# A change to a kernel

A Trainium2 kernel in raw Bass. Each change is traced through the code before it is run; then its result is given, and at the end why.

## The inputs

From the reference program:

~~~python
D_MODEL = 1024
BATCH = 1
SEQ = 256
DEPTH = 2
N_MIXERS = 2
N_EVEN = (DEPTH + 1) // 2
N_ODD = DEPTH // 2
N_MOD = 6
POOL_WINDOWS = (2, 4, 8, 16)
N_POOL_GROUPS = len(POOL_WINDOWS)
POOL_GROUP_DIM = D_MODEL // N_POOL_GROUPS
N_HEADS = 8
HEAD_DIM = D_MODEL // (2 * N_HEADS)
V_HEAD_DIM = 2 * HEAD_DIM
LAMBDA_VEC_INIT_STD = 0.1
N_BUCKETS = 32
MAX_DISTANCE = 128
Q_BLOCK = 128
D_FF = ((8 * D_MODEL // 3 + 255) // 256) * 256
N_EXPERTS = 8
TOP_K = 2
D_FF_EXPERT = 7 * D_MODEL // 2
EPS = 1e-6
kernel_name = "hybrid_pool_diffattn_moe_trunk"
_drawn_inputs = setup_inputs
def setup_inputs(seed: int = 0) -> dict:
    key = jax.random.key(seed)
    ks = jax.random.split(key, 17)
    f32 = jnp.float32
    D = D_MODEL
    nrm = lambda k, shape, fan_in: jax.random.normal(k, shape, f32) * (fan_in ** -0.5)
    return {
        "x": jax.random.normal(ks[0], (BATCH, SEQ, D), f32),
        "c": jax.random.normal(ks[1], (BATCH, D), f32),
        "w_mod": nrm(ks[2], (DEPTH, D, N_MOD * D), D) * 0.5,
        "b_mod": 0.01 * jax.random.normal(ks[3], (DEPTH, N_MOD * D), f32),
        "norm_g": 1.0 + 0.05 * jax.random.normal(ks[4], (DEPTH, 4, D), f32),
        "pool_w": nrm(ks[5], (N_EVEN, N_POOL_GROUPS, POOL_GROUP_DIM, POOL_GROUP_DIM), POOL_GROUP_DIM),
        "pool_scale": 1.0 + 0.1 * jax.random.normal(ks[6], (N_EVEN, D), f32),
        "w_qkv": nrm(ks[7], (N_ODD, D, 3 * D), D),
        "w_o": nrm(ks[8], (N_ODD, D, D), D),
        "subln_g": 1.0 + 0.05 * jax.random.normal(ks[9], (N_ODD, V_HEAD_DIM), f32),
        "lambda_vecs": LAMBDA_VEC_INIT_STD * jax.random.normal(ks[10], (N_ODD, 4, HEAD_DIM), f32),
        "rel_bias": 0.5 * jax.random.normal(ks[11], (N_BUCKETS, N_HEADS), f32),
        "ffn_w_gu": nrm(ks[12], (N_EVEN, D, 2 * D_FF), D),
        "ffn_w_down": nrm(ks[13], (N_EVEN, D_FF, D), D_FF),
        "w_router": nrm(ks[14], (N_ODD, D, N_EXPERTS), D),
        "moe_w_gu": nrm(ks[15], (N_ODD, N_EXPERTS, D, 2 * D_FF_EXPERT), D),
        "moe_w_down": nrm(ks[16], (N_ODD, N_EXPERTS, D_FF_EXPERT, D), D_FF_EXPERT),
    }
def setup_inputs(seed=0):
    import zlib
    import numpy as np
    out = dict(_drawn_inputs(seed))
    spreads = {}
    factors = {}
    for name, (base, spread) in spreads.items():
        noise = np.random.default_rng([zlib.crc32(name.encode()), seed]).standard_normal(out[name].shape)
        drawn = base * np.exp(spread * noise) if base else spread * noise
        out[name] = __import__('jax').numpy.asarray(drawn.astype(out[name].dtype))
    for name, factor in factors.items():
        out[name] = (out[name] * factor).astype(out[name].dtype)
    return out
~~~

## The kernel

This version passes the check below. Parts that the changes do not touch are left out, as marked.

~~~python
import math
from contextlib import ExitStack
import numpy as np
import concourse.bass as bass
from concourse import mybir
from concourse.alu_op_type import AluOpType as ALU
ACT = mybir.ActivationFunctionType
AX_X = mybir.AxisListType.X
F32 = mybir.dt.float32
F32R = mybir.dt.float32r
BF16 = mybir.dt.bfloat16
I32 = mybir.dt.int32
U32 = mybir.dt.uint32
P = 128
D = 1024
S = 256
T = S // P
# ... lines 18 to 30 left out
RAW = 6
SPL = 3
UNIT = 2048
# ... lines 34 to 40 left out
HEAD = [(1, 0), (1, 1), (1, 2), (1, 3), (0, 0), (0, 1), (2, 0), (0, 2), (2, 1), (0, 3), (2, 2), (2, 3),
# ... lines 42 to 58 left out
MIX_ORDER = (1, 0)
# ... lines 60 to 81 left out
ROW = [[0, 1, 2, 3, 4, 5], [6, 0, 1, 2, 3, 4]]
# ... lines 83 to 127 left out
def build_trunk(nc, x, c, w_mod, b_mod, norm_g, pool_w, pool_scale, w_qkv, w_o, subln_g, lambda_vecs,
# ... lines 129 to 135 left out
    with ExitStack() as ctx:
        def sb(name, shape, dt=F32):
            return ctx.enter_context(nc.sbuf_tensor(name, shape, dt))
        def sem(name):
            return ctx.enter_context(nc.semaphore(name))
# ... lines 141 to 143 left out
        raw = sb("raw", [P, RAW, UNIT])
# ... lines 145 to 148 left out
        xs = sb("xs", [P, T, D])
        hs = sb("hs", [P, T, D])
# ... lines 151 to 169 left out
        rstd = sb("rstd", [P, 16])
# ... lines 171 to 185 left out
        ident, ones, before, slots = (consts[:, i, :] for i in range(4))
# ... lines 187 to 228 left out
        halves = rows[:, :, :].rearrange("p r d -> p (r d)")
        ring = [raw[:, (R_MOE + i) % RAW, :] for i in range(RAW)] + [halves[:, 5 * D:7 * D]]
        for i in range(SPL):
            ring += [ring_w[:, h * SPL + (Q_WO + i) % SPL, :] for h in range(2)]
        ring += [halves[:, 0:2 * D], halves[:, 2 * D:4 * D], scr[:, 0:2 * D]]
# ... lines 234 to 246 left out
        wide_src = tmp[0:1, 0:2 * D]
# ... lines 248 to 250 left out
        moe_out = scr[:, 2048:4096].rearrange("p (t d) -> p t d", t=T)
# ... lines 252 to 255 left out
        hg = hs[:, 0, 0:256 * GROUPS]
# ... lines 257 to 268 left out
        def head_slot(r):
# ... lines 270 to 272 left out
            return raw[:, r % RAW, :], raw_loaded[r % RAW], raw_loads(r)
# ... lines 274 to 277 left out
        def scattered_ps(t, half):
            b0, b1 = SCATTER_BANK[t][2 * half:2 * half + 2]
            return ps[:, b0:b1 + 1, 0:256]
        def by_quarter(x):
            return x.rearrange("p (q d) -> p q d", q=2)
# ... lines 283 to 300 left out
        consts_loaded = sem("consts_loaded")
        more_consts_loaded = sem("more_consts_loaded")
        pool_loaded = [sem(f"pool_loaded{i}") for i in range(2)]
        small_loaded = sem("small_loaded")
        lam_loaded = sem("lam_loaded")
# ... lines 306 to 315 stand in the diff
        first_hi = sem("first_hi")
        first_lo = sem("first_lo")
        mcol_loaded = sem("mcol_loaded")
        cols_ps = sem("cols_ps")
        cols_ready = sem("cols_ready")
# ... lines 321 to 333 left out
        gated = sem("gated")
        scaled = sem("scaled")
        scale_folded = sem("scale_folded")
        ss_ready = sem("ss_ready")
        half_ready = sem("half_ready")
        half_ps = sem("half_ps")
        y_half = sem("y_half")
# ... lines 341 to 344 left out
        rstd_ready = sem("rstd_ready")
# ... lines 346 to 414 left out
        e_sg = sem("e_sg")
        e_act = sem("e_act")
        e_turned = sem("e_turned")
        y_ps = sem("y_ps")
# ... lines 419 to 424 stand in the diff
        sum_done = sem("sum_done")
        stored = sem("stored")
        ring_loaded = [raw_loaded[(R_MOE + i) % RAW] for i in range(RAW)] + slot_loaded
        def loads_at(m):
# ... lines 429 to 432 left out
        def _(sp):
            def load(r, rounds, halves):
                if 3 <= r < RAW + WIDE:
                    _, landed, n = head_slot(r - 3)
                    sp.wait_ge(landed, n)
                if RAW + WIDE <= r < R_FFN + RAW:
                    u = r - RAW - WIDE if r < 2 * RAW + WIDE else r - RAW
                    if HEAD[u][0] == 2:
                        sp.wait_ge(gate_done, u + 1 - summed(u))
                    else:
                        sp.wait_ge(head_done, summed(u))
                if r >= R_FFN + RAW:
                    sp.wait_ge(unit_done, finished(r - RAW))
                dst, landed, _ = head_slot(r)
                for view, src in halves(dst):
                    sp.dma_start(view, src).then_inc(landed, 16)
            def mod_unit(l, g, pair):
                def halves(dst):
                    for kk in range(2):
                        yield (dst[:, kk * D:(kk + 1) * D],
                               w_mod[l].rearrange("(p k) f -> p k f", k=KC)[:, pair * 2 + kk, g * D:(g + 1) * D])
                return halves
            def gu_unit(w, width, chunk, kh):
                def halves(dst):
                    v = dst.rearrange("p (k g j) -> p k g j", k=4, g=2)
                    src = w.rearrange("(k p) f -> p k f", p=P)
                    for g in range(2):
                        yield v[:, :, g, :], src[:, kh * 4:kh * 4 + 4, bass.ds(chunk * FC + g * width, FC)]
                return halves
            def down_unit(w, chunk):
                def halves(dst):
                    for j in range(2):
                        yield dst[:, j * D:(j + 1) * D], w[bass.ds((chunk * 2 + j) * P, P), :]
                return halves
            def col_unit(w, col, kh):
                def halves(dst):
                    v = dst.rearrange("p (k j) -> p k j", k=4)
                    src = w.rearrange("(k p) f -> p k f", p=P)
                    for i in range(2):
                        yield v[:, 2 * i:2 * i + 2, :], src[:, kh * 4 + 2 * i:kh * 4 + 2 * i + 2, col:col + 512]
                return halves
            sp.dma_start(silu_c[:, :], c.rearrange("a (p k) -> (a p) k", k=KC)).then_inc(c_loaded, 16)
            for r, (g, pair) in enumerate(HEAD):
                load(r, 0, mod_unit(0, g, pair))
                if r == 1:
                    sp.dma_start(pool_band, pool_in.rearrange("p (g s) -> p g s", g=4)).then_inc(pool_loaded[0], 16)
                    sp.dma_start(xs[:, :, :], x[0].rearrange("(t p) d -> p t d", p=P)).then_inc(x_loaded, 16)
                if r == 3:
                    sp.dma_start(poolw, pool_w[0].rearrange("g (c p) e -> p g c e", p=P)).then_inc(pool_loaded[1], 16)
# ... lines 482 to 498 left out
            def experts(ps_no):
                u0 = ps_no * NE * EXPERT_UNITS
                def unit(m, e, later, last, src):
                    i = m % RING
                    if ps_no == 0 and m < RING and not last:
                        if i < RAW:
                            sp.wait_ge(unit_done, finished(R_MOE + i - RAW))
                        elif i == RAW:
                            sp.wait_ge(unit_used, Q_WO + 1)
                        elif i < RAW + 1 + 2 * SPL:
                            sp.wait_ge(unit_used, Q_WO + 2 + (i - RAW - 1) // 2)
                        elif i == RAW + 1 + 2 * SPL:
                            sp.wait_ge(gated, 2 * T + 2)
                        elif i == RAW + 2 + 2 * SPL:
                            sp.wait_ge(h_ready, 4 * T)
                        else:
                            sp.wait_ge(lg_ps, 2)
                    if ps_no or m >= RING or later:
                        sp.wait_ge(unit_used, Q_MOE + u0 + m - RING + 1 + EXPERT_UNITS * e)
                    sp.dma_start(ring[i], src).then_inc(ring_loaded[i], 16)
# ... lines 519 to 544 left out
                else:
                    with sp.Fori(0, NE - 1) as e:
                        expert(e, False)
                over = None
                if ps_no == 0:
                    sp.wait_ge(route_ready, 1)
                    over = sp.value_load(flag[0:1, 0:1], min_val=0, max_val=1)
                expert(NE - 1, True)
                return over
            over = experts(0)
            with sp.If(over > 0):
# ... lines 556 to 564 stand in the diff
        @block.gpsimd
        def _(pool):
            pool.dma_start(mcol[0:6 * KC, :], b_mod[0, :].rearrange("(r j) -> r j", j=P)).then_inc(mcol_loaded, 16)
            for i in range(3):
                pool.dma_start(mcol[(6 + i) * KC:(7 + i) * KC, :],
                               norm_g[i // 2, 2 * (i % 2), :].rearrange("(r j) -> r j", j=P)).then_inc(mcol_loaded, 16)
# ... lines 571 to 578 stand in the diff
            pool.memset(bias_row[:, S:S + P], NEG).then_inc(dist_ready, 1)
            pool.memset(minus_half[:, :], -0.5).then_inc(half_ready, 1)
            pool.memset(rows[:, 5, :], 0.0).then_inc(rows_zeroed, 1)
            pool.memset(zeros[:, :], 0.0).then_inc(zeros_ready, 1)
            pool.wait_ge(rows_zeroed, 2)
            pool.dma_start(rows[0:1, 5, :], b_mod[0:1, 5 * D:6 * D]).then_inc(bmod_loaded[1], 16)
            def next_gain(i, before):
                pool.wait_ge(row_done, done_rank(*before))
                pool.dma_start(gain[:, i % 2, :], norm_g[i // 4, i % 4, :].partition_broadcast(P)).then_inc(gain_loaded[i % 2], 16)
            def inverse_roots(i, col):
                for t in range(T):
                    cc = 4 * i + col + t
                    pool.wait_ge(ss_ready, cc + 1)
                    if cc in IN_HALVES:
                        pool.tensor_scalar(ss[:, cc:cc + 1], ss[:, cc:cc + 1], ss_half[:, cc - Y1[0]:cc - Y1[0] + 1], EPS,
                                           ALU.add, ALU.add).then_inc(ms_ready, 1)
                    else:
                        pool.tensor_scalar(ss[:, cc:cc + 1], ss[:, cc:cc + 1], EPS, None, ALU.add).then_inc(ms_ready, 1)
                    pool.wait_ge(ms_ready, cc + 1)
                    pool.tensor_tensor(rstd[:, cc:cc + 1], ss[:, cc:cc + 1], minus_half[:, 0:1], ALU.pow).then_inc(rstd_ready, 1)
# ... lines 599 to 626 left out
            for i in range(4):
                pool.wait_ge(f_ahi, i + 3)
                part = slice(32 * i, 32 * i + 32)
                pool.dma_start(bias_rows[part].rearrange("q h k -> q (h k)"),
# ... lines 631 to 642 left out
            pool.dma_start(gain[:, 0, :], norm_g[1, 2, :].partition_broadcast(P)).then_inc(gain_loaded[0], 16)
# ... lines 644 to 649 left out
            pool.memset(moe_out, 0.0).then_inc(moe_cleared, 1)
            pool.wait_ge(moe_cleared, 3)
            for acc in acc_dram:
                pool.dma_start(acc[0:S, :].rearrange("(t p) d -> p t d", p=P), moe_out).then_inc(acc_cleared, 16)
                pool.dma_start(acc[S:S + P, :], moe_out[:, 0, :]).then_inc(acc_cleared, 16)
# ... lines 655 to 657 left out
            pool.dma_start(h_dram.rearrange("(t p) d -> p t d", p=P), hs[:, :, :]).then_inc(h_stored, 16)
            pool.wait_ge(h_stored, 16)
            pool.wait_ge(acc_cleared, 32 * ROUNDS)
            def experts(ps_no):
# ... lines 662 to 703 left out
                dst = moe_out
                if ps_no:
                    pool.wait_ge(g_turned, j0 + NE - 1)
                    dst = hs[:, :, :]
                pool.dma_start(dst, acc_dram[ps_no][0:S, :].rearrange("(t p) d -> p t d", p=P)).then_inc(acc_loaded, 16)
                return over
            over = experts(0)
# ... lines 711 to 717 stand in the diff
                act.wait_ge(raw_loaded[r % RAW], raw_loads(r) + 32 * rounds)
                if q >= SPL - 1:
                    act.wait_ge(unit_used, max(q - SPL + 1, 1) + qo)
                act.activation(whi[:, q % SPL, :], raw[:, r % RAW, :], ACT.Copy).then_inc(hi_ready, 1)
            def square_x(i, t):
# ... lines 723 to 726 left out
                act.activation(ysb[:, t, :], xs[:, t, :], ACT.Square, scale=D ** -0.5,
                               accum_out=ss[:, 4 * i + t:4 * i + t + 1]).then_inc(ss_ready, 1)
            def normalize_tile(i, t):
                act.wait_ge(rstd_ready, 4 * i + t + 1)
                act.activation(hs[:, t, :], xs[:, t, :], ACT.Copy, scale=rstd[:, 4 * i + t:4 * i + t + 1]).then_inc(h_ready, 1)
            def square_mixed(t):
                i = MIX_ORDER.index(t)
                act.wait_ge(mix_ps, i + 1)
                act.activation(hs[:, t, :].rearrange("p (h d) -> p h d", h=2), ps[:, 4 + 2 * t:6 + 2 * t, :],
                               ACT.Square, scale=D ** -0.5, accum_out=ss[:, 2 + i:3 + i]).then_inc(ss_ready, 1)
# ... lines 737 to 748 left out
            act.activation(bias_row[:, 0:S], ps[0:NH, 5, 0:S], ACT.Copy, scale=HD ** 0.5).then_inc(dist_ready, 1)
            def copy_wide(i, b, dst):
                act.wait_ge(wide_ps, i + 1)
                act.copy(dst.rearrange("p (h d) -> p h d", h=2), ps[:, b:b + 2, :]).then_inc(wide_ready, 1)
# ... lines 753 to 759 left out
            for b in range(4):
                act.wait_ge(pooled_ps, b + 1)
                for k in (2 * b, 2 * b + 1):
                    act.activation(pooled_t[:, k, :], ps[:, 4 + b, (k % 2) * S:(k % 2) * S + S], ACT.Copy,
                                   scale=modc[:, 0, k:k + 1]).then_inc(pooled_ready, 1)
# ... lines 765 to 776 left out
            def first_high(k):
                u, kk = divmod(k, 4)
                act.wait_ge(raw_loaded[(R_FFN + u) % RAW], raw_loads(R_FFN + u))
                part = slice(512 * kk, 512 * kk + 512)
                act.activation(whi[:, u, part], raw[:, (R_FFN + u) % RAW, part], ACT.Copy).then_inc(hi_ready if kk == 3 else first_hi, 1)
# ... lines 782 to 806 left out
            def modulate_tile(t, b):
                act.wait_ge(ht_ps, 4 + 2 * t + b + 1)
                for k0 in (4 * b, 4 * b + 2):
                    for k in (k0, k0 + 1):
                        act.activation(hv3[:, k, t * P:t * P + P], ps[:, 4 + 2 * t + b, (k % 4) * P:(k % 4) * P + P], ACT.Identity,
                                       scale=modc[:, 0, k:k + 1], bias=modc[:, 1, k:k + 1]).then_inc(ht_v, 1)
# ... lines 813 to 815 left out
            def square_down_half(t):
                act.wait_ge(half_ps, t + 1)
                act.activation(hs[:, t, 0:512], ps[:, 4 + 2 * t, :], ACT.Square, scale=D ** -0.5,
                               accum_out=ss_half[:, Y1[t] - Y1[0]:Y1[t] - Y1[0] + 1]).then_inc(y_half, 1)
            def square_down(t):
# ... lines 821 to 824 left out
                act.activation(hs[:, t, 512:D], ps[:, 5 + 2 * t, :], ACT.Square, scale=D ** -0.5,
                               accum_out=ss[:, Y1[t]:Y1[t] + 1]).then_inc(ss_ready, 1)
            def square_residual(t):
                act.wait_ge(tile_half, 3 * t + 2)
                act.activation(ysb[:, t, 0:512], xs[:, t, 0:512], ACT.Square, scale=D ** -0.5,
                               accum_out=ss_half[:, X2[t] - Y1[0]:X2[t] - Y1[0] + 1])
                act.wait_ge(x_done, T + t + 1)
                act.activation(ysb[:, t, 512:D], xs[:, t, 512:D], ACT.Square, scale=D ** -0.5,
                               accum_out=ss[:, X2[t]:X2[t] + 1]).then_inc(ss_ready, 1)
# ... lines 834 to 843 left out
            act.wait_ge(ss_ready, 4 * 2 + T)
# ... lines 845 to 847 left out
            def qkv_out(g):
                act.wait_ge(unit_used, Q_QKV + 2 * g + 2)
                b = 4 + 2 * (g % 2) if g else 0
                src = ps[:, b:b + 2, :]
                c = QKV_ORDER[g]
                if c < 4:
                    dst = qk_t[:, 4 * c:4 * c + 4, :].rearrange("p (b m) s -> p b (m s)", b=2)
                else:
                    dst = vs[:, :, (c - 4) * 512:(c - 3) * 512]
                act.copy(dst, src).then_inc(qkv_ready, 1)
# ... lines 858 to 865 left out
            def project_high(u):
# ... lines 867 to 869 left out
                act.activation(o_hi[u], raw[:, (R_WO + u) % RAW, :], ACT.Copy).then_inc(hi_ready, 1)
# ... lines 871 to 873 left out
            def exps(h):
                act.wait_ge(sc_max, h + 1)
                a, st = att_s[h % 3], stat[:, h % 4]
                for cc in range(2):
                    for t in range(T):
                        k0, k1 = (0, P) if t == 0 else (P, P + S)
                        act.activation(a[:, cc, k0:k1], a[:, cc, k0:k1], ACT.Exp, scale=HD ** -0.5,
                                       bias=st[:, 0, 2 * cc + t:2 * cc + t + 1],
                                       accum_out=st[:, 1, 2 * cc + t:2 * cc + t + 1]).then_inc(sc_exp, 1)
# ... lines 883 to 887 left out
            def o_copy(h):
                act.wait_ge(o_ps, h + 1)
                for t in range(T):
                    act.activation(hs[:, t, h * P:h * P + P], ps[:, VALUE_BANK[h], t * P:t * P + P], ACT.Copy,
                                   scale=stat[:, h % 4, 2, t:t + 1]).then_inc(o_ready, 1)
# ... lines 893 to 910 left out
            def turned_heads(b):
                act.wait_ge(ot_ps, b + 1)
                act.activation(thi[:, 512 * b:512 * b + 512], turned_bank(b), ACT.Copy, scale=subln[:, 1:2]).then_inc(ot_hi, 1)
# ... lines 914 to 922 left out
            def square_projected():
                act.wait_ge(wo_ps, 1)
                act.activation(hs[:, 0, :].rearrange("p (h d) -> p h d", h=2), ps[:, 4:6, :],
                               ACT.Square, scale=D ** -0.5, accum_out=ss[:, Y2[0]:Y2[0] + 1]).then_inc(ss_ready, 1)
            def square_sum():
                act.wait_ge(x_done, T * 2 + 1)
                act.activation(ysb[:, 0, :], xs[:, 0, :], ACT.Square, scale=D ** -0.5,
                               accum_out=ss[:, X3[0]:X3[0] + 1]).then_inc(ss_ready, 1)
            def square_projected_halves():
                act.wait_ge(unit_used, Q_MOE - 1)
                act.activation(hs[:, 1, 0:512], ps[:, 6, :], ACT.Square, scale=D ** -0.5,
                               accum_out=ss_half[:, Y2[1] - Y1[0]:Y2[1] - Y1[0] + 1]).then_inc(y_half, 1)
                act.wait_ge(unit_used, Q_MOE)
                act.activation(hs[:, 1, 512:D], ps[:, 7, :], ACT.Square, scale=D ** -0.5,
                               accum_out=ss[:, Y2[1]:Y2[1] + 1]).then_inc(ss_ready, 1)
            def square_sum_halves():
                act.wait_ge(tile_half, 3 * T + 2)
                act.activation(ysb[:, 1, 0:512], xs[:, 1, 0:512], ACT.Square, scale=D ** -0.5,
                               accum_out=ss_half[:, X3[1] - Y1[0]:X3[1] - Y1[0] + 1])
                act.wait_ge(x_done, T * 2 + 2)
                act.activation(ysb[:, 1, 512:D], xs[:, 1, 512:D], ACT.Square, scale=D ** -0.5,
                               accum_out=ss[:, X3[1]:X3[1] + 1]).then_inc(ss_ready, 1)
# ... lines 945 to 947 left out
            def parts_copied(i, src):
                act.wait_ge(shift_turned_ps, i + 2)
                act.copy((parts[0], parts[2], parts[1])[i], src).then_inc(shift_turned, 1)
# ... lines 951 to 971 left out
            def experts(ps_no):
# ... lines 973 to 982 left out
                def expert(e, first, last):
# ... lines 984 to 989 left out
                    if not last:
                        act.wait_ge(plan_moved, 2 * (b0 + e + 1))
                        act.wait_ge(unit_used, q0 + EXPERT_UNITS * (e + 1) + PRE)
                        for g in range(2):
                            ins = act.activation(y_rows[:, 256 * g:256 * g + 256], ps[:, 6, 256 * g:256 * g + 256], ACT.Copy,
                                                 scale=slot_gate[:, g:g + 1])
# ... lines 996 to 1016 left out
                return over
            over = experts(0)
            with act.If(over > 0):
                for ps_no in range(1, ROUNDS):
                    experts(ps_no)
            for t in range(T):
                act.wait_ge(sum_done, 2 * t + 1)
                act.activation(by_quarter(hs[:, t, 0:512]), scattered_ps(t, 0), ACT.Square, scale=D ** -0.5,
                               accum_out=ss_half[:, 14 + t - Y1[0]:15 + t - Y1[0]]).then_inc(y_half, 1)
# ... lines 1026 to 1032 stand in the diff
            links = [0]
            def link(ins):
                links[0] += 1
                ins.then_inc(link_s, 1)
                dve.wait_ge(link_s, links[0])
            def low(r, q, rounds=0, qo=0):
                dve.wait_ge(hi_ready, q + 1 + qo)
                dve.tensor_tensor(wlo[:, q % SPL, :], raw[:, r % RAW, :], whi[:, q % SPL, :].bitcast(F32),
                                  ALU.subtract).then_inc(unit_done, 1)
            def low_from(dst, src, hi_part, sem_out):
                dve.tensor_tensor(dst, src, hi_part.bitcast(F32), ALU.subtract).then_inc(sem_out, 1)
            def gemv_unit(r, l, g, cols, n, rounds=0, ro=0, no=0):
# ... lines 1045 to 1048 left out
                dve.scalar_tensor_tensor(row, raw[:, r % RAW, 0:D], cols(0), row, ALU.mult, ALU.add).then_inc(gemv, 1)
                dve.wait_ge(gemv, n + 1 + no)
                dve.scalar_tensor_tensor(row, raw[:, r % RAW, D:2 * D], cols(1), row, ALU.mult, ALU.add).then_inc(unit_done, 1)
# ... lines 1052 to 1054 left out
            def gate_unit(pair):
                src, landed, n = head_slot(HEAD.index((2, pair)))
# ... lines 1057 to 1062 left out
                link(dve.scalar_tensor_tensor(row, src[:, 0:D], silu_c[:, 2 * pair:2 * pair + 1], row, ALU.mult, ALU.add))
                dve.scalar_tensor_tensor(row, src[:, D:2 * D], silu_c[:, 2 * pair + 1:2 * pair + 2], row,
                                         ALU.mult, ALU.add).then_inc(gate_done, 1)
            def finish_rows(l, groups):
                for g in groups:
                    dve.wait_ge(row_ps, row_rank(l, g))
                    b = ROW_BANK[l][g]
                    src = ps[:, b:b + 2, :]
                    row = rows[:, ROW[l][g], :].rearrange("p (h d) -> p h d", h=2)
                    i = 4 * l + ROW_GAIN[g]
                    gv = gain[:, i % 2, :].rearrange("p (h d) -> p h d", h=2)
# ... lines 1074 to 1077 left out
                    if g % 3 == 1:
                        dve.scalar_tensor_tensor(row, src, 1.0, gv, ALU.add, ALU.mult).then_inc(row_done, 1)
                    else:
                        dve.tensor_tensor(row, src, gv, ALU.mult).then_inc(row_done, 1)
            def inverse_root(i, col):
                cc = 4 * i + col
                dve.wait_ge(rstd_ready, cc + 1)
                return rstd[:, cc:cc + 1]
            def residual_mixer():
                gv = rows[:, ROW[0][2], :].rearrange("p (h d) -> p h d", h=2)
                dve.wait_ge(row_done, done_rank(0, 2))
                for t in range(T):
                    dve.wait_ge(ss_ready, 3 + MIX_ORDER.index(t))
                    dve.tensor_tensor(rows[:, t, :].rearrange("p (h d) -> p h d", h=2), ps[:, 4 + 2 * t:6 + 2 * t, :], gv,
                                      ALU.mult).then_inc(gated, 1)
                    rs = inverse_root(0, 2 + MIX_ORDER.index(t))
                    dve.wait_ge(gated, t + 1)
                    dve.scalar_tensor_tensor(xs[:, t, :], rows[:, t, :], rs, xs[:, t, :], ALU.mult, ALU.add).then_inc(x_done, 1)
            def gated_tile(l, g, t, y_col):
                gv = rows[:, ROW[l][g], :].rearrange("p (h d) -> p h d", h=2)
                dve.wait_ge(ss_ready, y_col + 1)
                dve.tensor_tensor(ysb[:, t, :].rearrange("p (h d) -> p h d", h=2), ps[:, 4 + 2 * t:6 + 2 * t, :], gv,
                                  ALU.mult).then_inc(gated, 1)
            def residual_tile(t, base, y_col):
                dve.wait_ge(rstd_ready, y_col + 1)
                dve.wait_ge(gated, base + t + 1)
                dve.scalar_tensor_tensor(xs[:, t, :], ysb[:, t, :], rstd[:, y_col:y_col + 1], xs[:, t, :],
                                         ALU.mult, ALU.add).then_inc(x_done, 1)
            def scale_columns(i, n, src):
                dve.wait_ge(col_ps, n)
                dve.scalar_tensor_tensor(modc[:, 4, :], src, 1.0, cols[:, 3 * i + 1, :], ALU.add, ALU.add).then_inc(col_step, 1)
# ... lines 1109 to 1139 left out
            def first_low(k):
# ... lines 1141 to 1145 left out
                part = slice(512 * kk, 512 * kk + 512)
                dve.tensor_tensor(wlo[:, u, part], raw[:, (R_FFN + u) % RAW, part], whi[:, u, part].bitcast(F32),
                                  ALU.subtract).then_inc(unit_done if kk == 3 else first_lo, 1)
            def low_shifted(k):
                part = slice(k * S, k * S + S)
                dve.wait_ge(ht_hi, k + 1)
                dve.scalar_tensor_tensor(tlo[:, part], hv[:, part], modc[:, 3, k:k + 1], thi[:, part].bitcast(F32),
# ... lines 1153 to 1197 left out
            def gated_halves(t):
                gv = rows[:, ROW[0][5], :]
                dve.wait_ge(y_half, t + 1)
                dve.tensor_tensor(ysb[:, t, 0:512], ps[:, 4 + 2 * t, :], gv[:, 0:512], ALU.mult).then_inc(tile_half, 1)
                dve.wait_ge(ss_ready, Y1[t] + 1)
                dve.tensor_tensor(ysb[:, t, 512:D], ps[:, 5 + 2 * t, :], gv[:, 512:D], ALU.mult).then_inc(gated, 1)
            def residual_halves(t):
                rs = rstd[:, Y1[t]:Y1[t] + 1]
                dve.wait_ge(rstd_ready, Y1[t] + 1)
                dve.wait_ge(tile_half, 3 * t + 1)
                dve.scalar_tensor_tensor(xs[:, t, 0:512], ysb[:, t, 0:512], rs, xs[:, t, 0:512], ALU.mult, ALU.add).then_inc(tile_half, 1)
                dve.wait_ge(gated, T + t + 1)
                dve.scalar_tensor_tensor(xs[:, t, 512:D], ysb[:, t, 512:D], rs, xs[:, t, 512:D], ALU.mult, ALU.add).then_inc(x_done, 1)
            def normalize_tile(t):
                rs = rstd[:, X2[t]:X2[t] + 1]
                dve.wait_ge(rstd_ready, X2[t] + 1)
                dve.wait_ge(tile_half, 3 * t + 2)
                dve.tensor_scalar(hs[:, t, 0:512], xs[:, t, 0:512], rs, None, ALU.mult).then_inc(tile_half, 1)
                dve.wait_ge(x_done, T + t + 1)
                dve.tensor_scalar(hs[:, t, 512:D], xs[:, t, 512:D], rs, None, ALU.mult).then_inc(h_ready, 1)
# ... lines 1218 to 1220 left out
            def attention_columns(h):
                a, b = slice(4 * h, 4 * h + 4), 3 - h
# ... lines 1223 to 1225 left out
            def low_pair(t, i):
                dve.wait_ge(ht_hi, HT_PARTS + 4 * t + i + 1)
                part = (slice(None), slice(2 * i, 2 * i + 2), slice(t * P, t * P + P))
                low_from(tlo3[part], hv3[part], thi3[part], ht_lo)
            def low_half(h, sem_out):
                a, sl = slice(h * D, h * D + D), (Q_QKV + 1) % SPL
                dve.wait_ge(hi_ready, Q_QKV + 2)
                dve.tensor_tensor(wlo[:, sl, a], raw[:, (R_QKV + 1) % RAW, a], whi[:, sl, a].bitcast(F32), ALU.subtract).then_inc(sem_out, 1)
# ... lines 1234 to 1241 left out
            dve.tensor_tensor_reduce(ysb[:, 1, :], xs[:, 1, :], xs[:, 1, :], 1.0 / D, 0.0, ALU.mult, ALU.add,
                                     ss[:, X2[1]:X2[1] + 1]).then_inc(ss_ready, 1)
# ... lines 1244 to 1248 left out
            def low_first_group(h):
                a, sl = slice(h * D, h * D + D), (Q_QKV + 2) % SPL
                dve.wait_ge(hi_ready, Q_QKV + 3)
                return dve.tensor_tensor(wlo[:, sl, a], raw[:, R_GROUP[1] % RAW, a], whi[:, sl, a].bitcast(F32), ALU.subtract)
# ... lines 1253 to 1264 left out
            def project_low(u):
                dve.wait_ge(hi_ready, Q_WO + u + 1)
                x, y = raw[:, (R_WO + u) % RAW, :], o_hi[u].bitcast(F32)
# ... lines 1268 to 1274 left out
            def row_max(h):
# ... lines 1276 to 1281 left out
                for cc in range(2):
                    for t in range(T):
                        k0, k1 = (0, P) if t == 0 else (P, P + S)
                        ins = dve.tensor_tensor_reduce(a[:, cc, k0:k1], ps[:, 2 * (h % 2) + cc, k0:k1],
                                                       bias_t[:, h, P:S] if t == 0 else bias_t[:, h, :], 1.0, NEG,
                                                       ALU.add, ALU.max, st[:, 0, 2 * cc + t:2 * cc + t + 1])
# ... lines 1288 to 1298 left out
            def head_square(h):
# ... lines 1300 to 1302 left out
                for t in range(T):
                    o = hs[:, t, h * P:h * P + P]
# ... lines 1305 to 1310 left out
            def head_norm(pair):
                dve.wait_ge(orstd_ready, pair + 1)
                for h in (2 * pair, 2 * pair + 1):
                    for t in range(T):
                        o = hs[:, t, h * P:h * P + P]
# ... lines 1316 to 1360 left out
            def shifted_tile(t):
                dve.wait_ge(rstd_ready, X3[t] + 1)
                dve.wait_ge(scaled, t + 1)
                dve.scalar_tensor_tensor(hs[:, t, :], hs[:, t, :], rstd[:, X3[t]:X3[t] + 1], rows[:, ROW[1][3], :],
# ... lines 1365 to 1368 left out
            dve.tensor_tensor(hs[:, 0, :], xs[:, 0, :], rows[:, ROW[1][4], :], ALU.mult).then_inc(scaled, 1)
            shifted_tile(0)
            gv, sv, rs = rows[:, ROW[1][2], :], rows[:, ROW[1][4], :], rstd[:, Y2[1]:Y2[1] + 1]
            left, right = slice(0, 512), slice(512, D)
            dve.wait_ge(y_half, T + 1)
            dve.tensor_tensor(ysb[:, 1, left], ps[:, 6, :], gv[:, left], ALU.mult).then_inc(tile_half, 1)
            dve.wait_ge(ss_ready, Y2[1] + 1)
            dve.tensor_tensor(ysb[:, 1, right], ps[:, 7, :], gv[:, right], ALU.mult).then_inc(gated, 1)
            dve.wait_ge(rstd_ready, Y2[1] + 1)
            dve.wait_ge(tile_half, 3 * T + 1)
            dve.scalar_tensor_tensor(xs[:, 1, left], ysb[:, 1, left], rs, xs[:, 1, left], ALU.mult, ALU.add).then_inc(tile_half, 1)
            dve.wait_ge(gated, 2 * T + 2)
            dve.scalar_tensor_tensor(xs[:, 1, right], ysb[:, 1, right], rs, xs[:, 1, right], ALU.mult, ALU.add).then_inc(x_done, 1)
            dve.wait_ge(tile_half, 3 * T + 2)
            dve.tensor_tensor(hs[:, 1, left], xs[:, 1, left], sv[:, left], ALU.mult).then_inc(tile_half, 1)
            dve.wait_ge(x_done, 2 * T + 2)
            dve.tensor_tensor(hs[:, 1, right], xs[:, 1, right], sv[:, right], ALU.mult).then_inc(scaled, 1)
# ... lines 1386 to 1390 left out
            link(dve.scalar_tensor_tensor(lg, ps[:, 5, 0:NE], rstd[:, X3[1]:X3[1] + 1], shift_lg, ALU.mult, ALU.add))
# ... lines 1392 to 1421 left out
            def experts(ps_no):
# ... lines 1423 to 1457 left out
                def times_up(c, n, used):
# ... lines 1459 to 1462 left out
                    for g in range(GROUPS):
                        a = slice(QUARTER * g, QUARTER * g + QUARTER)
# ... lines 1465 to 1513 left out
                        expert(e, False, False)
                over = None
                if ps_no == 0:
                    dve.wait_ge(route_ready, 1)
                    over = dve.value_load(flag[0:1, 0:1], min_val=0, max_val=1)
                expert(NE - 1, False, True)
                return over
            def add_scattered(ps_no, done, stay=False):
                for t in range(T):
                    for half in range(2):
                        dve.wait_ge(scat_ps, 4 * ps_no + 2 * t + half + 1)
                        src = scattered_ps(t, half)
                        dst = by_quarter(moe_out[:, t, half * 512:half * 512 + 512])
                        dve.tensor_tensor(src if stay else dst, dst, src, ALU.add).then_inc(done, 1)
            over = experts(0)
            with dve.If(over > 0):
                dve.wait_ge(acc_loaded, 16)
                for ps_no in range(1, ROUNDS):
                    add_scattered(ps_no - 1, scat_done)
                    link_less = dve.tensor_scalar(posm[:, :, :], posm[:, :, :], float(-CAP), None, ALU.add)
                    link_less.then_inc(over_ready, 1)
                    dve.wait_ge(over_ready, ps_no)
                    experts(ps_no)
                    dve.wait_ge(acc_loaded, 16 * (ps_no + 1))
                    dve.wait_ge(scat_done, 4 * ps_no)
                    dve.tensor_tensor(moe_out, moe_out, hs[:, :, :], ALU.add).then_inc(acc_added, 1)
                    dve.wait_ge(acc_added, ps_no)
                dve.wait_ge(scat_ps, 4 * ROUNDS)
            dve.wait_ge(acc_loaded, 16)
            add_scattered(0, sum_done, stay=True)
            gv = rows[:, ROW[1][5], :]
            dve.wait_ge(row_done, done_rank(1, 5))
            for t in range(T):
# ... lines 1547 to 1553 stand in the diff
                    x = by_quarter(xs[:, t, half * 512:half * 512 + 512])
                    dve.scalar_tensor_tensor(x, scattered_ps(t, half), rs, x, ALU.mult, ALU.add).then_inc(out_ready, 1)
        @block.tensor
        def _(pe):
            def row_sum(l, g):
                for h in range(2):
                    mm = pe.matmul(bank(ROW_BANK[l][g] + h), ones, rows[:, ROW[l][g], h * 512:h * 512 + 512], start=True, stop=True)
                mm.then_inc(row_ps, 1)
            def turn_heads(b):
                pe.wait_ge(on_ready, 2 * b + 2)
                if b > 1:
                    pe.wait_ge(ot_lo, b - 1)
                for k in (2 * b, 2 * b + 1):
                    for t in range(T):
                        c0 = (k % 2) * S + t * P
                        mm = pe.transpose(turned_bank(b)[:, c0:c0 + P], hs[:, t, k * P:k * P + P], ident)
# ... lines 1570 to 1581 left out
            def head_units(units):
                for r in units:
                    g, pair = HEAD[r]
                    src, landed, n = head_slot(r)
                    pe.wait_ge(landed, n)
                    for kk in range(2):
                        k = 2 * pair + kk
                        for j in range(4):
                            mm = pe.matmul(tile_out(j, HEAD_BANK[g], 0, 256), silu_c[:, k:k + 1].broadcast_to([P, 32]),
                                           src[:, kk * D + 256 * j:kk * D + 256 * j + 256],
# ... lines 1592 to 1602 left out
            pe.wait_ge(mcol_loaded, 64)
            pe.transpose(ps[:, 6, 0:9 * KC], mcol, ident[0:9 * KC, 0:9 * KC]).then_inc(cols_ps, 1)
            pe.wait_ge(small_loaded, 32)
            pe.matmul(ps[0:NH, 5, 0:S], relb, onehot, start=True, stop=True).then_inc(dist_ps, 1)
            def spread(i, b):
# ... lines 1608 to 1614 stand in the diff
            pe.wait_ge(wide_ready, 1)
            pe.wait_ge(pool_placed, 2)
            for g in range(4):
                mm = pe.matmul(ps[:, 3, g * EDGE:g * EDGE + EDGE], ones, pool_band[:, g, 0:EDGE], start=(g == 0), stop=True,
                               skip_group_check=True)
# ... lines 1620 to 1623 left out
            for b in range(4):
                for t in range(T):
                    for k in (2 * b, 2 * b + 1):
                        c0 = (k % 2) * S
                        g = k // 2
                        if t == 0:
                            mm = pe.matmul(ps[:, 4 + b, c0:c0 + BAND], hs[:, 0, k * P:k * P + P], pool_band[:, g, 0:BAND],
                                           start=(k % 2 == 0), stop=False, skip_group_check=True)
                        else:
# ... lines 1633 to 1639 stand in the diff
                for g in range(4):
                    for k in range(2):
                        mm = pe.matmul(ps[:, 4 + 2 * t + g // 2, (g % 2) * FC:(g % 2) * FC + FC],
                                       pooled_t[:, 2 * g + k, t * P:t * P + P], poolw[:, g, k, :],
# ... lines 1644 to 1655 left out
            def turn(t):
                pe.wait_ge(h_ready, T + t + 1)
                for b in range(4):
                    for k in (2 * b, 2 * b + 1):
                        c0 = (k % 2) * S + t * P
                        mm = pe.transpose(ps[:, 4 + b, c0:c0 + P], hs[:, t, k * P:k * P + P], ident)
# ... lines 1662 to 1665 left out
            pe.wait_ge(gated, 1)
            keep_clock(3, 16)
            turn_columns(4)
            pe.wait_ge(gated, T)
# ... lines 1670 to 1699 left out
            def ffn_down(s, r, q):
# ... lines 1701 to 1703 left out
                for jj in range(2):
                    for t in range(T):
                        a = slice(jj * S + t * P, jj * S + t * P + P)
                        for half in range(2):
                            w = slice(jj * D + half * 512, jj * D + half * 512 + 512)
                            mm = three(bank(4 + 2 * t + half), ahi[:, a], alo[:, a], whi[:, sl, w], wlo[:, sl, w], False, False, True)
# ... lines 1710 to 1722 left out
            def down_tile(t, hi_part, lo_part, sl, last):
                for half in range(2):
                    for jj in range(2):
                        a = slice(jj * S + t * P, jj * S + t * P + P)
                        w = slice(jj * D + half * 512, jj * D + half * 512 + 512)
                        mm = three(bank(4 + 2 * t + half), hi_part[:, a], lo_part[:, a], whi[:, sl, w], wlo[:, sl, w],
                                   False, last and jj == 1, True)
                    if last and half == 0:
# ... lines 1731 to 1748 left out
            def turn_normalized(t):
                for b in range(2):
# ... lines 1751 to 1754 left out
                    for k in range(4 * b, 4 * b + 4):
                        mm = pe.transpose(ps[:, 4 + 2 * t + b, (k % 4) * P:(k % 4) * P + P], hs[:, t, k * P:k * P + P], ident)
# ... lines 1757 to 1775 left out
            for t in range(T):
                for kh in range(2):
# ... lines 1778 to 1782 left out
                    for kk in range(4):
                        k, w = 4 * kh + kk, slice(kk * 512, kk * 512 + 512)
# ... lines 1785 to 1796 left out
            def last_values(k):
                kh, kk = divmod(k, 4)
                q, w = Q_QKV + 10 + kh, slice(kk * 512, kk * 512 + 512)
# ... lines 1800 to 1806 left out
            def scores(h):
# ... lines 1808 to 1811 left out
                for q0, n in ((0, P), (P, S)):
                    for cc in range(2):
                        rows_c = slice(cc * HD, cc * HD + HD)
                        mm = pe.matmul(ps[:, 2 * (h % 2) + cc, q0:q0 + n], qk_t[rows_c, h, q0:q0 + P], qk_t[rows_c, NH + h, 0:n],
                                       start=True, stop=True)
                mm.then_inc(sc_ps, 1)
            def values(h):
# ... lines 1819 to 1825 left out
                b, at, cols = VALUE_BANK[h], att_at[h % 2], slice(h * P, h * P + P)
# ... lines 1827 to 1862 left out
            for t in range(T):
                if t:
                    pe.wait_ge(row_done, done_rank(1, 4))
                for u in range(4):
                    half, kh = u % 2, u // 2
# ... lines 1868 to 1873 left out
                    for kk in range(4):
# ... lines 1875 to 1877 left out
                        k, w = 4 * kh + kk, slice(kk * 512, kk * 512 + 512)
                        if t == 0 and half == 0 and k % 2 == 0:
                            pe.wait_ge(ot_lo, k // 2 + 1)
                        lo = o_lo[u][:, w] if u or kk < 2 else (ahi, alo)[kk - 2][:, :]
                        mm = three(bank(4 + 2 * t + half), thi3[:, k, t * P:t * P + P], tlo3[:, k, t * P:t * P + P],
# ... lines 1883 to 1887 left out
            def turn_tokens(t):
                for b in range(2):
# ... lines 1890 to 1894 left out
                    for k in range(4 * b, 4 * b + 4):
                        mm = pe.transpose(ps[:, 2 * t + b, (k % 4) * P:(k % 4) * P + P], hs[:, t, k * P:k * P + P], ident)
# ... lines 1897 to 1901 left out
            def router(out, src, first=None):
                for k in range(KC):
                    if first is not None and k % 4 == 0:
                        pe.wait_ge(ht32_ready, first + k // 4)
                    lanes = slice(32 * (k % 4), 32 * (k % 4) + 32)
                    mm = pe.matmul(out[lanes, :], wr_wide[:, k, :], src[:, k, :], start=(k < 4), stop=(k >= 4), skip_group_check=True)
# ... lines 1908 to 1924 left out
            pe.wait_ge(gated, 2 * T + 2)
# ... lines 1926 to 1935 left out
            def experts(ps_no):
                u0, j0, n0 = ps_no * NE * EXPERT_UNITS, ps_no * NE, ps_no * NE * NCE
                def gather():
                    pe.wait_ge(h_ready, 4 * T)
                    for b in range(2):
                        for k in range(4 * b, 4 * b + 4):
                            for t in range(T):
                                mm = pe.matmul(ps[:, 3 + b, (k % 4) * P:(k % 4) * P + CAP],
                                               hs[:, t, k * P:k * P + P],
# ... lines 1945 to 2088 left out
~~~

## The check

Each version is built for the chip and then run in the instruction-level simulator with its race detector on. The run must end, and the outputs must be finite and agree with the reference within bounds. A version can fail by a data race, a semaphore race, a deadlock, NaN or inf, wrong values, a read of memory that it has not written, or a refusal by the build. The simulator fills memory that was never written with NaN and refuses most reads of bytes that still belong to an earlier tile.

## Change 1, to the kernel above

~~~diff
--- before.py
+++ after.py
@@ -306,10 +306,9 @@
         pool_placed = sem("pool_placed")
         subln_loaded = sem("subln_loaded")
         wr_loaded = sem("wr_loaded")
-        scale_loaded = sem("scale_loaded")
+        wide_loaded = sem("wide_loaded")
         gain_loaded = [sem(f"gain_loaded{i}") for i in range(2)]
         bmod_loaded = [sem(f"bmod_loaded{i}") for i in range(4)]
-        first_gain_loaded = sem("first_gain_loaded")
         wide_ps = sem("wide_ps")
         wide_ready = sem("wide_ready")
         head_copied = sem("head_copied")
@@ -419,6 +418,7 @@
         y_left = sem("y_left")
         y_right = sem("y_right")
         out_ready = sem("out_ready")
+        first_out_ready = sem("first_out_ready")
         stored_half = sem("stored_half")
         scat_ps = sem("scat_ps")
         scat_done = sem("scat_done")
@@ -556,9 +556,9 @@
                 for ps_no in range(1, ROUNDS):
                     experts(ps_no)
             rows_out = out[0].rearrange("(t p) d -> p t d", p=P)
-            sp.wait_ge(out_ready, 2)
+            sp.wait_ge(first_out_ready, 2)
             sp.dma_start(rows_out[:, 0, :], xs[:, 0, :]).then_inc(stored, 16)
-            sp.wait_ge(out_ready, 3)
+            sp.wait_ge(out_ready, 1)
             sp.dma_start(rows_out[:, 1, 0:512], xs[:, 1, 0:512]).then_inc(stored, 16)
             sp.wait_ge(stored, 16 * 2)
             sp.wait_ge(stored_half, 16)
@@ -571,8 +571,8 @@
             pool.dma_start(consts[:, 0:2, :], consts_in[:, 0:2 * P].rearrange("p (i s) -> p i s", i=2)).then_inc(consts_loaded, 16)
             pool.dma_start(relb, rel_bias).then_inc(small_loaded, 16)
             pool.dma_start(onehot, onehot_in).then_inc(small_loaded, 16)
-            pool.dma_start(wide_src[:, 0:D], pool_scale[0:1, :]).then_inc(scale_loaded, 16)
-            pool.dma_start(wide_src[:, D:2 * D], norm_g[0, 1:2, :]).then_inc(first_gain_loaded, 16)
+            pool.dma_start(wide_src[:, 0:D], pool_scale[0:1, :]).then_inc(wide_loaded, 16)
+            pool.dma_start(wide_src[:, D:2 * D], norm_g[0, 1:2, :]).then_inc(wide_loaded, 16)
             pool.memset(rows[:, 2, :], 0.0).then_inc(rows_zeroed, 1)
             pool.wait_ge(rows_zeroed, 1)
             pool.dma_start(rows[0:1, 2, :], b_mod[0:1, 2 * D:3 * D]).then_inc(bmod_loaded[0], 16)
@@ -711,7 +711,16 @@
             with pool.If(over > 0):
                 for ps_no in range(1, ROUNDS):
                     experts(ps_no)
+            def first_tile():
+                cc = 4 * 3 + 2
+                pool.wait_ge(rstd_ready, cc + 1)
+                for half in range(2):
+                    part = slice(half * 512, half * 512 + 512)
+                    pool.wait_ge(gated, T * 3 + half + 1)
+                    pool.scalar_tensor_tensor(xs[:, 0, part], moe_out[:, 0, part], rstd[:, cc:cc + 1], xs[:, 0, part],
+                                              ALU.mult, ALU.add).then_inc(first_out_ready, 1)
             inverse_roots(3, 2)
+            first_tile()
         @block.scalar
         def _(act):
             def high(r, q, rounds=0, qo=0):
@@ -1026,7 +1035,7 @@
                 act.wait_ge(sum_done, 2 * t + 2)
                 act.activation(by_quarter(hs[:, t, 512:D]), scattered_ps(t, 1), ACT.Square, scale=D ** -0.5,
                                accum_out=ss[:, 14 + t:15 + t]).then_inc(ss_ready, 1)
-            act.wait_ge(out_ready, 4)
+            act.wait_ge(out_ready, 2)
             act.dma_start(out[0, P:S, 512:D], xs[:, 1, 512:D]).then_inc(stored_half, 16)
         @block.vector
         def _(dve):
@@ -1547,7 +1556,10 @@
                 for half in range(2):
                     y = scattered_ps(t, half)
                     dve.wait_ge((y_half, ss_ready)[half], (T + 2, 15)[half] + t)
-                    dve.tensor_tensor(y, y, by_quarter(gv[:, half * 512:half * 512 + 512]), ALU.mult).then_inc(gated, 1)
+                    z = y if t else by_quarter(moe_out[:, t, half * 512:half * 512 + 512])
+                    dve.tensor_tensor(z, y, by_quarter(gv[:, half * 512:half * 512 + 512]), ALU.mult).then_inc(gated, 1)
+                if t == 0:
+                    continue
                 rs = inverse_root(3, 2 + t)
                 for half in range(2):
                     dve.wait_ge(gated, T * 3 + 2 * t + half + 1)
@@ -1608,7 +1620,7 @@
                 for h in range(2):
                     mm = pe.matmul(bank(b + h), ones[0:1, :], wide_src[:, i * D + h * 512:i * D + h * 512 + 512], start=True, stop=True)
                 mm.then_inc(wide_ps, 1)
-            pe.wait_ge(scale_loaded, 16)
+            pe.wait_ge(wide_loaded, 32)
             spread(0, 2)
             head_units(range(2, 4))
             turn_columns(1)
@@ -1633,7 +1645,6 @@
                             mm = pe.matmul(ps[:, 4 + b, c0 + P:c0 + S], hs[:, 1, k * P:k * P + P], pool_m[:, g, :],
                                            start=False, stop=True, skip_group_check=True)
                 mm.then_inc(pooled_ps, 1)
-            pe.wait_ge(first_gain_loaded, 16)
             spread(1, 1)
             head_units((4, 5))
             def mix(t):
~~~

### Trace

1. The hunks, in order.
 - Semaphores: `scale_loaded` and `first_gain_loaded` go, `wide_loaded` comes.
 - `first_out_ready` is added, so the semaphore total is unchanged.
 - SP stores: tile 0 now waits `first_out_ready` 2, and the left half of tile 1 waits `out_ready` 1.
 - Pool DMAs: both rows of `wide_src` increment `wide_loaded`.
 - Pool gains `first_tile()` after `inverse_roots(3, 2)`. It touches `xs[:, 0]`, `moe_out[:, 0]`, `rstd[:, 14]`, `gated` and `first_out_ready`.
 - ACT's final store waits `out_ready` 2 instead of 4.
 - DVE: tile 0's gate writes `moe_out`, and tile 0's residual is skipped.
 - PE: the wait before `spread(0, 2)` becomes `wide_loaded` 32, and the wait before `spread(1, 1)` is removed.

2. Can `wide_loaded` 32 be met early by a mixture of the two loads? The DMA page in the Trainium skill warns that an intermediate count on a shared semaphore does not say which bytes landed. The increments are 16 for `wide_src[:, 0:D]` and 16 for `wide_src[:, D:2 * D]`. The only printed wait is 32, which is the sum of both, so partial completions of the two cannot add up to it. At 32 all 2048 elements have landed.

3. Removed wait: `spread(1, 1)` reads `wide_src` elements 1024 to 2047. It follows `spread(0, 2)` on the PE queue, whose wait of 32 already covers that row. Could the stronger wait make a cycle? Both Pool DMAs are issued near the head of the Pool stream, after the `mcol` and consts loads. None of the printed lines before them has a Pool wait on PE. The first wait printed after them is `rows_zeroed`, on Pool's own memset. No cycle. The old names appear in no printed line after the change.

4. The `gated` counts, with T = 2. `residual_mixer` adds 2 (1, 2), `gated_halves` adds 2 (waits use `T + t + 1`: 3, 4), and layer 1's mixer ends at `2 * T + 2` = 6. In the final loop tile 0 gives 7 and 8, and tile 1 gives 9 and 10. Pool waits `T * 3 + half + 1`: 7 for half 0, 8 for half 1. DVE's remaining waits `T * 3 + 2 * t + half + 1` with t = 1 are 9 and 10. All agree, and all increments come from the one DVE queue in order.

5. `moe_out` as the new destination: is it still being read when DVE overwrites it? `add_scattered(0, sum_done, stay=True)` reads `moe_out[:, t, half]` and writes PSUM, incrementing `sum_done` to 1, 2, 3, 4. The gate of tile 0 half 0 waits `y_half` 4. The earlier counts are 2 from `square_down_half` and 1 from `square_projected_halves`, so 4 is ACT's square of tile 0 half 0, which itself waited `sum_done` 1. Half 1 waits `ss_ready` 15, whose ACT instruction waited `sum_done` 2. Each overwrite therefore follows the completed read of the same half.

6. Could a DMA still touch `moe_out`? The Pool load into `moe_out` increments `acc_loaded`, and DVE waits 16 before the final add. The zero stores out of it are closed by Pool's `acc_cleared` wait of `32 * ROUNDS`. In the overflow path `experts(ps_no)` on Pool loads into `hs`, and DVE's own adds into `moe_out` are waited with `acc_added`. The ring's last slot lies within `scr[:, 0:2 * D]`, columns 0 to 2047, while `moe_out` is `scr[:, 2048:4096]`: disjoint.

7. Shapes: z is `by_quarter(moe_out[:, 0, 512 wide])`, [128, 2, 256]; y is `ps[:, b0:b1 + 1, 0:256]`; the gain half has the same split. Only one DVE input is in PSUM. Pool's later flat read `moe_out[:, 0, part]` covers the same 512 columns. Every element of a half is written before its `gated` increment, so Pool reads no unwritten bytes.

8. The Pool instruction: `pool.scalar_tensor_tensor(xs, moe_out, rstd, xs)`. Every operand is SBUF, so the rule that GpSimd cannot access PSUM is kept; that is why the gate result had to leave PSUM. All are float32 from partition 0, with a [128, 1] scalar. Whether this form is legal on Pool, the Trainium skill does not say. The printed Pool code uses `tensor_scalar` with a pointer scalar and `tensor_tensor` with pow, not this builder. This stays a small open risk.

9. Order of `rstd[:, 14]`: Pool writes it in `inverse_roots(3, 2)` with `rstd_ready` 15. `first_tile` waits `cc + 1` = 15 with cc = 4 * 3 + 2 = 14. The GPSIMD page says consecutive Pool instructions are not a barrier between cores; here the semaphore wait supplies the order.

10. `xs[:, 0]`: its last writer is DVE's layer 1 residual. `square_sum` on ACT waits `x_done` 5 before reading that tile into `ysb`, and ACT later issues the final squares. Pool's wait on `gated` 7 is downstream of `y_half` 4, which follows that ACT work in its FIFO queue. ACT's completed read is also signalled by the `ss_ready` of X3[0], long consumed by Pool's roots. DVE's read into `hs[:, 0, :]` increments `scaled`, and the routing follows from it. Pool's in-place write is ordered behind all of these. DVE's concurrent writes are in `xs[:, 1]`, disjoint columns.

11. Deadlock check. Pool's `inverse_roots(3, 2)` waits `ss_ready` 15, then 16, before `first_tile`. The 16 comes from ACT's tile 1 square, needing `sum_done` 4, which DVE gives in `add_scattered` before the gate loop. DVE never waits for Pool's `first_tile`; it waits `rstd_ready` 16 for tile 1, which Pool gives earlier in its own stream. No loop.

12. PSUM banks: DVE's gate no longer rewrites tile 0's banks, and no residual reads them, so accesses shrink there. Does dropping the residual of tile 0 bring DVE's tile 1 gate beside an ACT square? The gate waits `y_half` 5 and `ss_ready` 16, as before. In the old code tile 0's root needed only `ss_ready` 15, so the removed residual gave no order against ACT's tile 1 squares. `SCATTER_BANK` is left out, but no new unordered pair arises.

13. Stores. Pool increments `first_out_ready` once per half, so 2 requires both completions and SP then stores `xs[:, 0]`. DVE increments `out_ready` to 1 after tile 1's left half and 2 after the right. SP stores `xs[:, 1, 0:512]` at 1; ACT stores `xs[:, 1, 512:D]` at 2. `stored` reaches 32 and `stored_half` 16, as the final SP waits require.

14. Values: tile 0 becomes (y * gain) * rstd + x, the same formula as DVE's, in float32 through SBUF.

15. Weighing: no race, missing count or cycle was found. The riskiest new access is Pool's read of `moe_out[:, 0, part]` together with its write of `xs[:, 0, part]`, closed by `pool.wait_ge(gated, T * 3 + half + 1)`. The remaining doubt is the builder's acceptance of `scalar_tensor_tensor` on Pool. The forecast is that the version will pass.

Verdict before the run: it passes the check (chance of passing: 84 in 100).

### Result

The version was refused by the build.

~~~text
ValueError: I-2829: Engine Pool is invalid for TensorScalarPtr instruction. Must be DVE. A scalar_tensor_tensor runs only on the Vector engine (DVE), and the compiler refuses the program. Use nc.vector.scalar_tensor_tensor
  line 2097, in kernel: build_trunk(nc, out=out, **aps)
  line 565, in build_trunk: @block.gpsimd
  line 723, in _: first_tile()
  line 720, in first_tile: pool.scalar_tensor_tensor(xs[:, 0, part], moe_out[:, 0, part], rstd[:, cc:cc + 1], xs[:, 0, part],
~~~

## Trying a fix

Step 8 left this doubt open: the message refuses line 720, `pool.scalar_tensor_tensor` in `first_tile()`, because that builder runs only on DVE. The repair keeps the work on Pool: `tensor_scalar` multiplies by `rstd`, `tensor_tensor` adds `xs`, with `first_out_ready` waits between; its total becomes 4 for SP's store.

~~~diff
--- before.py
+++ after.py
@@ -557,5 +557,5 @@
                     experts(ps_no)
             rows_out = out[0].rearrange("(t p) d -> p t d", p=P)
-            sp.wait_ge(first_out_ready, 2)
+            sp.wait_ge(first_out_ready, 4)
             sp.dma_start(rows_out[:, 0, :], xs[:, 0, :]).then_inc(stored, 16)
             sp.wait_ge(out_ready, 1)
@@ -718,6 +718,8 @@
                     part = slice(half * 512, half * 512 + 512)
                     pool.wait_ge(gated, T * 3 + half + 1)
-                    pool.scalar_tensor_tensor(xs[:, 0, part], moe_out[:, 0, part], rstd[:, cc:cc + 1], xs[:, 0, part],
-                                              ALU.mult, ALU.add).then_inc(first_out_ready, 1)
+                    pool.tensor_scalar(moe_out[:, 0, part], moe_out[:, 0, part], rstd[:, cc:cc + 1], None,
+                                       ALU.mult).then_inc(first_out_ready, 1)
+                    pool.wait_ge(first_out_ready, 2 * half + 1)
+                    pool.tensor_tensor(xs[:, 0, part], moe_out[:, 0, part], xs[:, 0, part], ALU.add).then_inc(first_out_ready, 1)
             inverse_roots(3, 2)
             first_tile()
~~~

`inverse_roots` already builds `tensor_scalar` with a pointer scalar and `tensor_tensor` on Pool, so both forms should be accepted. The counts run 1, 2, 3, 4: Pool waits 1 and 3 before its adds, and SP waits 4. The new in-place write of `moe_out` follows DVE's gate through `gated` 7 and 8. The remaining risk is a race or value fault that the build refusal hid, perhaps in a left-out use of `scr`; that risk looks small. Chance of passing: 87 in 100.

The patched version passed the check.

The run confirms that the build accepts Pool's `tensor_scalar` with the `rstd` pointer scalar and the `tensor_tensor` add, and that the counts up to 4 pass the race detector; the patched version was not run on a chip. The patch cures the fault. Tile 0's residual stays on Pool and each half still starts on its own `gated` count; the price is a second Pool instruction per half with a wait between.

## Why change 1 failed

The build's own message gives the rule that decides the case: a `scalar_tensor_tensor` is accepted on the Vector engine alone, whatever its operands and waits are. Before the change every printed call of it was on `dve`, and Pool's printed compute calls were `memset`, `tensor_scalar` and `tensor_tensor`, so no printed line broke the rule.

On a chip. The build refuses this version, so no program exists and nothing reaches a chip.

The trace in hindsight. Step 8 singled out the failing call and went wrong in how it closed. It noted that Pool's printed code uses `tensor_scalar` and `tensor_tensor`, "not this builder", and then called this "a small open risk". Legality of a new instruction on its engine was the deciding question. The printed code gave a pointer, though no proof: many `scalar_tensor_tensor` calls, all on `dve`, none on `pool`. Checking that the operands are in SBUF does not settle which engine accepts the instruction.

Step 15 named the read of `moe_out` and the write of `xs` as the riskiest access, closed by a wait; the risk lay in the instruction itself. The patched version keeps that access and that wait, with `moe_out` now also written in place, and it passed.

The deciding counts of steps 2, 4, 9 and 13 hold for change 1 as written; in the patched version SP's first store waits `first_out_ready` 4 in place of 2.

To carry over. When a change moves work to another engine, check that this engine accepts that instruction before checking its operands and waits; a `scalar_tensor_tensor` is refused on Pool and must be issued on the Vector engine, or be split into instructions that Pool accepts, as the patch does with its waits.
